# A change to a kernel

A Trainium2 kernel in raw Bass. Each change is traced through the code before it is run; then its result is given, and at the end why.

## The inputs

From the reference program:

~~~python
D_MODEL = 2048
BATCH = 1
SEQ = 256
DEPTH = 1
CHUNK = 64
CONV_WIDTH = D_MODEL
CONV_K = 3
SSM_WIDTH = D_MODEL // 2
SSM_GROUP = 16
SSM_GROUPS = SSM_WIDTH // SSM_GROUP
SSM_STATE = 64
DT_MIN = 0.001
DT_MAX = 0.1
RMS_EPS = 1e-6
_SIZES = (CONV_WIDTH, CONV_WIDTH, CONV_WIDTH, CONV_WIDTH,
          SSM_WIDTH, SSM_WIDTH,
          D_MODEL, D_MODEL)
N_IN = int(sum(_SIZES))
SPLITS = tuple(int(s) for s in np.cumsum(_SIZES)[:-1])
HEAD_DIM = 64
ATTN_WIDTH = D_MODEL // 2
RWKV_WIDTH = D_MODEL - ATTN_WIDTH
N_ATTN_HEADS = ATTN_WIDTH // HEAD_DIM
N_RWKV_HEADS = RWKV_WIDTH // HEAD_DIM
DILATED_PATTERNS = ((128, 1), (512, 4), (2048, 16))
REL_BUCKETS = 32
REL_MAX_DIST = 2048
RWKV_DECAY_RANK = max(32, int(round(1.8 * RWKV_WIDTH ** 0.5 / 32)) * 32)
RWKV_A_RANK = max(32, int(round(1.8 * RWKV_WIDTH ** 0.5 / 32)) * 32)
RWKV_GATE_RANK = max(32, int(round(0.6 * RWKV_WIDTH ** 0.8 / 32)) * 32)
IN_COLS = 3 * ATTN_WIDTH + RWKV_COLS
GN_EPS = 64e-5
def setup_inputs(seed=0):
    out = dict(first_inputs(seed))
    for name, value in second_inputs(seed + 1).items():
        if name != "x":
            out[name + "_2"] = value
    return out
def setup_inputs(seed=0):
    import zlib
    import numpy as np
    out = dict(_drawn_inputs(seed))
    spreads = {}
    factors = {'norm_g': 4.303,
     'a_re': 64.0,
     'a_im': 64.0,
     'log_dt': 64.0,
     'b_re': 64.0,
     'b_im': 64.0,
     'c_re': 64.0,
     'c_im': 64.0,
     'b_glu': 64.0,
     'rwkv_w_up_2': 2.884,
     'rwkv_a0_2': 3.196,
     'rwkv_k_k_2': 28.604,
     'rwkv_ln_w_2': 2.88,
     'rwkv_ln_b_2': 7.432}
    for name, (base, spread) in spreads.items():
        noise = np.random.default_rng([zlib.crc32(name.encode()), seed]).standard_normal(out[name].shape)
        drawn = base * np.exp(spread * noise) if base else spread * noise
        out[name] = __import__('jax').numpy.asarray(drawn.astype(out[name].dtype))
    for name, factor in factors.items():
        out[name] = (out[name] * factor).astype(out[name].dtype)
    return out
~~~

## The kernel

This version passes the check below. Parts that the changes do not touch are left out, as marked.

~~~python
import math
from contextlib import ExitStack
import numpy as np
import concourse.bass as bass
from concourse import mybir
F32 = mybir.dt.float32
F32R = mybir.dt.float32r
BF16 = mybir.dt.bfloat16
ALU = mybir.AluOpType
ACT = mybir.ActivationFunctionType
AX = mybir.AxisListType
P = 128
L = 256
D = 2048
KB = D // P
SSM = 1024
SB = SSM // P
STATE_TILES = 64 * 64 // P
TPB = STATE_TILES // SB
# ... lines 20 to 49 left out
PCOLS = {}
# ... lines 51 to 58 left out
CCOLS = {}
# ... lines 60 to 66 left out
class At:
    def __init__(self, c, m=0, i=None):
        self.c, self.m, self.i = c, m, i
    def __add__(self, k):
        return At(self.c + k, self.m, self.i)
    def v(self, k=0):
        return self.c + k if self.i is None else self.i * self.m + (self.c + k)
    def turns(self, ring, k=0):
        assert self.m % ring == 0
        n = self.c // ring + k
        return n if self.i is None else self.i * (self.m // ring) + n
class Links:
# ... lines 79 to 84 left out
    def wait(self):
        n = self.base + self.k
        self.eng.wait_ge(self.sem, n if self.i is None else self.i * self.per + n)
# ... lines 88 to 93 left out
def hybrid_kernel(nc, wmain, wdown, bst_dram, cst_dram, par_dram, const_dram, x_dram, lora_dram,
                  gup_dram, bias_dram, out_dram):
    ctx = ExitStack()
    with ctx:
        base = -(-nc.sbuf_base // 64) * 64
        ctx.enter_context(nc.sbuf_tensor("arena", [P, nc.sbuf_usable_end // 4 - base // 4 - 32], F32))
        K = 1024
        def at(name, offset, shape, dtype=F32):
            return nc.alloc_sbuf_tensor_at(name, [P, *shape], dtype, offset=base + offset)
        def sem(name):
            return ctx.enter_context(nc.semaphore(name))
# ... lines 105 to 108 left out
        par = at("par", 64 * K, [NPAR])
        const = at("const", 66 * K, [NCONST])
        small = 73 * K
        rstd = at("rstd", small, [L])
        rstd2 = at("rstd2", small + 1 * K, [L])
        acc = at("acc", small + 2 * K, [2, L])
        tz = at("tz", small + 4 * K, [2, L])
        gt = at("gt", small + 6 * K, [2, L])
        f = at("f_val", small + 8 * K, [2, L])
        tmp = at("tmp", small + 10 * K, [2, L])
        sq = at("sq", small + 12 * K, [2, L])
        gg = at("gg", small + 14 * K, [KB])
        phi = at("phi", small + 14 * K + 64, [STATE_TILES])
        rho = at("rho", small + 14 * K + 192, [STATE_TILES])
        work = small + 14 * K + 320
        def wk(name, kb, shape, dtype=F32):
            assert base + work + kb * K + 4 * int(np.prod(shape)) <= nc.sbuf_usable_end, name
            return at(name, work + int(kb * K), shape, dtype)
# ... lines 127 to 129 left out
        xs, xh, xl = hilo("xs", 0, KB)
        yas, yah, yal = hilo("yas", 32, KB)
        ug = at("u_then_gelu", 48 * K, [SB, L])
        szb = at("silu_zb", 56 * K, [SB, L])
        sga = wk("gate_a", 64, [KB, L])
        x0 = wk("x_first", 64, [KB, L])
        rawh, rawl = wk("x_raw_h", 80, [KB, L], F32R), at("x_raw_l", 48 * K, [KB, L], F32R)
        xsq = [wk("x_sq", 50, [4, L]), wk("x_sq_a", 54, [4, L]), wk("x_sq_b", 58, [4, L])]
        uraw = wk("u_raw", 98, [SB, L])
        sgb = wk("sig_gb", 80, [KB, L])
        vbuf = tz[:, 0, :]
        convv = sq[:, 0, :]
        convc = wk("conv_cgv", 119, [L + 2])
        ones0, eps0 = gt[:, 0, 0:P], gt[:, 1, 0:1]
        cosi = wk("cos_t", 80, [TPB, L])
# ... lines 145 to 155 stand in the diff
        cw = wk("c_work", 40, [2, STATE_TILES, 32])
        sv = {n: wk("s_" + n, 48 + i / 8, [STATE_TILES]) for i, n in enumerate(
            ["dt", "theta", "kk", "t0", "t1", "t2", "abs", "sin", "cos", "er", "den", "lr", "li",
             "kre", "kim", "nkim"])}
        ybs, ybh, ybl = hilo("ybs", 0, SB)
        yos, yoh, yol = hilo("yos", 48, SB)
        ms, mh, ml = hilo("ms", 0, KB)
        ns, nh, nl = hilo("ns", 32, KB)
# ... lines 164 to 176 left out
        pc = at("chunk_decay", small + 8 * K + 256, [8, NCH])
# ... lines 178 to 185 left out
        xv = at("x_chunk", small + 6 * K, [8, CH])
        state = wk("state", 62, [8, CH])
        gsb = [at("out_gate_a", small + 2 * K, [4, L]), wk("out_gate_b", 72, [4, L])]
# ... lines 189 to 198 left out
        main = ctx.enter_context(nc.psum_tensor("ps_main", [P, 4, 512], F32))
        aux = ctx.enter_context(nc.psum_tensor("ps_aux", [P, 4, 512], F32))
        def par_c(name, j):
            c, w = PCOLS[name]
            if isinstance(j, int):
                return par[:, c + j:c + j + 1]
            return par[:, bass.ds(j + c, 1)]
# ... lines 206 to 211 left out
        bank_free = [sem(f"bank_free{b}") for b in range(4)]
# ... lines 213 to 219 left out
        u_staged, ones_ready, c_prime, ga_copied, ga_sig = sem("u_staged"), sem("ones_ready"), sem("c_prime"), sem("ga_copied"), sem("ga_sig")
# ... lines 221 to 226 left out
        b_loaded, c_staged, turns_ready, frac_ready, trig_ready = (
            sem("b_loaded"), sem("c_staged"), sem("turns_ready"), sem("frac_ready"), sem("trig_ready"))
        bu_ready, bu_used, h_ready, h_used, y_used = sem("bu_ready"), sem("bu_used"), sem("h_ready"), sem("h_used"), sem("y_used")
# ... lines 230 to 250 left out
                             "pn_ready", "pt_mm", "pt_sb", "o_mm", "att_ready"))
        rwkv_ready, act_ready = sem("rwkv_ready"), sem("act_ready")
        out_ready = sem("out_ready")
        qk_free, bonus_out = [sem("qk_free0"), sem("qk_free1")], sem("bonus_out")
        wa_free, x3h_ready = [sem("wa_free0"), sem("wa_free1")], sem("x3h_ready")
        def down_width(u):
            return U if u < 5 else U // 2
# ... lines 258 to 267 stand in the diff
             "g2", "mt", "n", "sa", "y", "s"])}
        DV = {n: k + 1 for k, n in enumerate(
            ["n2t", "n4t", "w2", "w4", "w8", "qt", "t1", "gm0", "g1", "gm1", "sa", "nf", "w1", "s"])}
        AC = {n: k + 1 for k, n in enumerate(["n2", "vt", "n4", "n8", "bkt", "x", "q", "md", "q2", "mt", "y"])}
        MM_NEXT, DV_NEXT = ("g0", "g2", "n", "s"), ("gm0", "gm1", "nf", "w1", "s")
        A, B, C = [aux[:, 0], aux[:, 1]], [aux[:, 2], aux[:, 3]], [main[:, 2], main[:, 3]]
        OUT = {"n2": A, "n2t": C, "vt": B, "n4": A, "n4t": C, "w2": B, "n8": A, "w4": C, "bkt": B, "w8": A, "x": C,
               "qt": B, "q": A, "md": C, "q2": B, "g1": C, "mt": A, "n": C, "sa": B, "y": A}
        G0, G2, S = aux[:, 0:2, :], aux[:, 2:4, :], aux[:, 2, :]
        PART = (4, 4, 4, 2, 2)
        def steps(names, left_out, name, last):
            order = list(names)
            k, n = order.index(name), 1
# ... lines 281 to 285 left out
        def _(sp):
# ... lines 287 to 301 left out
            with sp.Fori(0, KB // 4) as i:
# ... lines 303 to 315 left out
        def _(pool):
            link = Links(pool, pool_link)
            pool.sem_inc(h_ready, GO)
            def scan_b(i):
                src = bst_dram[0] if isinstance(i, int) else bst_dram[bass.ds(i, 1)].rearrange("a p n -> p (a n)")
                pool.dma_start(bstage[:, :, :].rearrange("p a n -> p (a n)"), src).then_inc(b_loaded, 16)
            def scan_c(i):
                src = cp[:, 0, :, :, :].rearrange("p a b c -> p (a b c)") if isinstance(i, int) else (
                    cp[:, bass.ds(i, 1), :, :, :].rearrange("p z a b c -> p (z a b c)"))
                nc.gpsimd.tensor_copy(cstage[:, :, :, :].rearrange("p a b c -> p (a b c)"), src).then_inc(c_staged, 1)
            def scan_out(i, t):
                cb = cosi[:, t, :].unsqueeze(1).to_broadcast([P, 2, L])
                sb_ = sini[:, t, :].unsqueeze(1).to_broadcast([P, 2, L])
                pool.wait_ge(gs_ready, i * TPB + (t + 1))
# ... lines 330 to 338 stand in the diff
                if not last:
                    pool.wait_ge(h_ready, i * TPB + 2 + GO)
                scan_out(i, 2)
                scan_out(i, 3)
                if not last:
                    pool.wait_ge(bu_ready, i * TPB + TPB)
                    scan_b(i + 1)
                    pool.wait_ge(h_used, i * TPB + TPB + GO)
                    scan_c(i + 1)
            def c_part(part, a, b):
# ... lines 349 to 352 left out
                dst = cp[:, :, :, part, :].rearrange("p a b c -> p (a b) c")
                nc.gpsimd.tensor_tensor(dst, cw[:, 0, :, :], cw[:, 1, :, :], ALU.subtract).then_inc(c_prime, 1)
                pool.wait_ge(c_prime, part + 1)
# ... lines 356 to 369 left out
            pool.wait_ge(m_ready, KB)
# ... lines 371 to 386 left out
            with pool.Fori(1, PAIRS // 2) as i:
                for s in range(2):
                    pool.wait_ge(e_ready, i * 4 + (2 * s - 2 + GO))
# ... lines 390 to 392 left out
        def _(act):
            def split_hi(n, width=U):
                s = n.c % RING
                act.wait_ge(w_loaded[s], n.turns(RING, 1) * 16)
                if n.i is not None or n.c >= RING:
                    act.wait_ge(unit_used, n.v(1 - RING))
                nc.scalar.activation(whi[:, s, 0:width], raw[:, s, 0:width], ACT.Copy).then_inc(hi_ready, 1)
            def gate(func, out, k, g, bias=0.0):
                act.wait_ge(bank_free[g.c % 4], g.turns(4, 1))
                nc.scalar.activation(out, tz[:, k.c % 2, :], func, bias=bias).then_inc(gate_out, 1)
            for counted in (pt_sb, ga_copied):
                act.sem_inc(counted, GO)
# ... lines 405 to 426 left out
            def normal_hi(k):
                j0, j1 = PIECES[k]
                act.wait_ge(xn_ready, k + 1)
                nc.scalar.activation(xh[:, j0:j1, :], x0[:, j0:j1, :], ACT.Copy).then_inc(xhi_ready, 1)
            def finished(n):
                act.wait_ge(unit_used, n.v(1))
            def drain(func, out, src, g):
                return nc.scalar.activation(out, src, func).then_inc(bank_free[g.c % 4], 1)
            def bank(g):
                return main[:, g.c % 4, 0:L]
            def slot(t, j):
                return t[:, bass.ds(j, 1), :].rearrange("p a n -> p (a n)")
            n0, g0 = UNIT0["u"], BLOCK0["u"]
            for b in range(8):
                split_hi(At(n0 + 2 * b + 3))
                split_hi(At(n0 + 2 * b + 4))
                if b == 3:
                    act.wait_ge(ssq_ready, 1)
                    nc.scalar.activation(tmp[:, 0, :], aux[:, 3, 0:L], ACT.Sqrt, bias=eps0, scale=1.0 / D).then_inc(root_ready, 1)
# ... lines 446 to 451 left out
                drain(ACT.Copy, uraw[:, b, :], bank(At(g0 + b)), At(g0 + b))
# ... lines 453 to 470 left out
            for b in range(8):
# ... lines 472 to 475 left out
                drain(ACT.Silu, szb[:, b, :], bank(At(g0 + b)), At(g0 + b))
            def angles(i):
                c, _ = CCOLS["iota"]
                for t in range(TPB):
                    at_t = phi[:, i * TPB + t:i * TPB + t + 1] if isinstance(i, int) else phi[:, bass.ds(i * TPB + t, 1)]
                    ins = nc.scalar.activation(frac[:, t, :], const[:, c:c + L], ACT.Copy, scale=at_t)
                ins.then_inc(turns_ready, 1)
            def trig(i):
                act.wait_ge(frac_ready, i + 1)
                act.wait_ge(h_ready, i * TPB + GO)
# ... lines 486 to 490 left out
            def conv(i, i0, last=False):
                for p, kind in enumerate(KINDS):
                    q = p // 5
                    n, g = At(n0 + 20 * i0 + 2 * p, 20, i), At(g0 + 8 * i0 + conv_bank(p), 8, i)
# ... lines 495 to 501 left out
                    if p == 4 and not last:
                        act.wait_ge(bu_ready, i * TPB + TPB)
                        stage_u(i + 1)
                    if kind == "za":
                        finished(n + 1)
                        act.wait_ge(ya_ready, At(2 * i0 + q + 1, 2, i).v())
                        drain(ACT.Silu, gt[:, q, :], bank(g), g)
                    elif kind == "v":
                        finished(n + 1)
                        act.wait_ge(bank_free[(g.c - 3) % 4], At(g.c - 3, 8, i).turns(4, 1))
                        drain(ACT.Copy, vbuf, bank(g), g)
                    elif kind == "ga":
                        finished(n + 1)
                        j = 2 * i0 + q if i is None else i * 2 + (2 * i0 + q)
                        nc.scalar.activation(slot(sga, j) if i is not None else sga[:, j, :], aux[:, 3, 0:L], ACT.Copy)\
                            .then_inc(ga_copied, 1)
            def stage_u(i):
                nc.scalar.activation(ustage[:, :], slot(ug, i) if not isinstance(i, int) else ug[:, i, :], ACT.Copy)\
                    .then_inc(u_staged, 1)
            act.wait_ge(u_scaled, 1)
            stage_u(0)
            angles(0)
            trig(0)
            with act.Fori(0, SB - 1) as i:
# ... lines 526 to 530 left out
            for b in range(16):
                split_hi(At(n0 + 2 * b + 3))
                split_hi(At(n0 + 2 * b + 4))
                if b == 0:
                    act.wait_ge(y_used, SB + GO)
                    nc.scalar.activation(ug[:, :, :], ug[:, :, :], ACT.Gelu_apprx_tanh).then_inc(gelu_ready, 1)
                finished(At(n0 + 2 * b + 1))
                drain(ACT.Sigmoid, sgb[:, b, :], bank(At(g0 + b)), At(g0 + b))
                if b in (4, 5, 6, 7):
                    j = 4 * b - 16
                    nc.scalar.activation(sga[:, j:j + 4, :], sga[:, j:j + 4, :], ACT.Sigmoid).then_inc(ga_sig, 1)
            n0 = UNIT0["outa"]
            for b in range(16):
                split_hi(At(n0 + 2 * b + 3))
                split_hi(At(n0 + 2 * b + 4))
                if b in (2, 4, 6, 8):
# ... lines 547 to 549 left out
                    nc.scalar.activation(ybh[:, j:j + 2, :], ug[:, j:j + 2, :], ACT.Copy).then_inc(ybh_ready, 1)
            n0, g0 = UNIT0["glu"], BLOCK0["glu"]
            for b in range(8):
# ... lines 553 to 556 left out
                nc.scalar.activation(gt[:, b % 2, :], main[:, (g0 + b) % 4, 0:L], ACT.Sigmoid,
                                     bias=par_c("b_glu", b)).then_inc(bank_free[(g0 + b) % 4], 1)
            n0 = UNIT0["outb"]
            for b in range(16):
                split_hi(At(n0 + b + 3))
                act.wait_ge(f_ready, b + 1)
                nc.scalar.activation(mh[:, b, :], f[:, b % 2, :], ACT.Copy).then_inc(mh_ready, 1)
            n0 = UNIT0["wo"]
            with act.Fori(0, 4) as i:
                for b in range(4):
# ... lines 567 to 572 left out
                    nc.scalar.activation(sq[:, 1, :], xj, ACT.Square, scale=par_c("final_g", j)).then_inc(sq_ready, 1)
# ... lines 574 to 591 left out
            for b in range(24):
# ... lines 593 to 599 left out
                if 1 <= b <= 8:
# ... lines 601 to 603 left out
                    nc.scalar.activation(rs[:, j, :], kr[:, j, :], ACT.Square, scale=par_c("k_k", j)).then_inc(kk_ready, 1)
# ... lines 605 to 639 left out
            def values(p):
                act.wait_ge(vt_mm, p + 1 + GO)
# ... lines 642 to 671 left out
            def out_gate(c):
                act.wait_ge(gu_mm, 4 * (c // 2) + 4)
                half = gsb[c // 2]
                nc.scalar.activation(half[:, 2 * (c % 2):2 * (c % 2) + 2, :].rearrange("p j n -> p (j n)"),
                                     main[:, c % 2, :], ACT.Copy).then_inc(gate_sb, 1)
# ... lines 677 to 686 left out
            def variance(i):
                act.wait_ge(gn_mm, 2 * i + 2)
                nc.scalar.activation(grt[:, :, :].rearrange("p j n -> p (j n)"), aux[:, 2, :], ACT.Copy).then_inc(gn_var, 1)
# ... lines 690 to 694 left out
            def rwkv_high(i, t):
                act.wait_ge(gn_done, i + 1)
                nc.scalar.activation(rwh[:, :, t], vr[:, :, t], ACT.Copy).then_inc(rwh_ready, 1)
            out_gate(0)
            out_gate(1)
            def core(i, last):
                def copy(name, dst):
                    act.wait_ge(core_mm, i * len(MM) + MM[name] + GO)
# ... lines 703 to 710 left out
                act.wait_ge(core_mm, i * len(MM) + MM["vt"] + GO)
# ... lines 712 to 721 left out
                act.wait_ge(core_mm, i * len(MM) + MM["bkt"] + GO)
# ... lines 723 to 743 left out
                act.wait_ge(core_mm, i * len(MM) + MM["y"] + GO)
# ... lines 745 to 760 left out
            def x3_high(j):
                g = At(BLOCK0["woutb"] + j)
                act.wait_ge(bank_free[g.c % 4], g.turns(4, 1))
                nc.scalar.activation(x3h[:, j, :], x[:, j, :], ACT.Copy, scale=par_c("norm2", j)).then_inc(x3h_ready, 1)
# ... lines 765 to 784 left out
            def down(i, c=0, last=False):
                for b in range(4):
# ... lines 787 to 790 left out
                    act.wait_ge(res_ready, j + (KB + 1))
# ... lines 792 to 799 left out
        def _(dve):
            V = nc.vector
            link = Links(dve, dve_link)
            for counted in (bu_used, y_used, e_ready, att_ready):
                dve.sem_inc(counted, GO)
# ... lines 805 to 810 left out
            def bank(g):
                return main[:, g.c % 4, 0:L]
            def evac(ins, g):
                return ins.then_inc(bank_free[g.c % 4], 1)
# ... lines 815 to 819 left out
            def split_value(val, hi, lo, ready):
                link(V.tensor_copy(hi, val))
                V.tensor_tensor(lo, val, hi.bitcast(F32), ALU.subtract).then_inc(ready, 1)
            def blk(t, j):
                if isinstance(j, int):
                    return t[:, j, :]
                return t[:, bass.ds(j, 1), :].rearrange("p a n -> p (a n)")
# ... lines 827 to 857 left out
            V.tensor_tensor(xsq[0][:, 0:2, :], xsq[0][:, 0:2, :], xsq[0][:, 2:4, :], ALU.add).then_inc(xsq_summed, 1)
# ... lines 859 to 891 left out
            def scan_parameters(b):
                if b == 0:
# ... lines 894 to 898 left out
                    link(V.scalar_tensor_tensor(s["t0"], s["kk"], -PI_A, s["theta"], ALU.mult, ALU.add))
                    link(V.scalar_tensor_tensor(s["t1"], s["kk"], -PI_B, s["t0"], ALU.mult, ALU.add))
                    link(V.scalar_tensor_tensor(s["t2"], s["kk"], -PI_C, s["t1"], ALU.mult, ALU.add))
                    link(V.tensor_scalar(s["t2"], s["t2"], 1.0 / TWO_PI, 0.5, ALU.mult, ALU.min))
                    V.tensor_scalar(phi[:, :], s["t2"], -0.5, None, ALU.max).then_inc(s_dve, 1)
                if b == 3:
                    dve.wait_ge(s_act, 4)
                    link(V.tensor_tensor(s["t0"], rho[:, :], s["cos"], ALU.mult))
                    link(V.tensor_scalar(s["t0"], s["t0"], 1.0, None, ALU.subtract))
# ... lines 908 to 910 left out
                    link(V.tensor_tensor(s["den"], s["den"], s["t2"], ALU.add))
# ... lines 912 to 914 left out
                    link(V.tensor_tensor(s["kre"], s["t0"], s["lr"], ALU.mult))
                    link(V.tensor_tensor(s["t2"], s["t1"], s["li"], ALU.mult))
                    link(V.tensor_tensor(s["kre"], s["kre"], s["t2"], ALU.add))
                    link(V.tensor_tensor(s["kim"], s["t1"], s["lr"], ALU.mult))
                    link(V.tensor_tensor(s["t2"], s["t0"], s["li"], ALU.mult))
                    link(V.tensor_tensor(s["kim"], s["kim"], s["t2"], ALU.subtract))
                    V.tensor_scalar(s["nkim"], s["kim"], -1.0, None, ALU.mult).then_inc(scan_const, 1)
            n0 = At(UNIT0["zb"])
            for b in range(8):
                lead(n0 + 2 * b)
                scan_parameters(b)
                if b == 1:
                    dve.wait_ge(bank_free[3], 2)
                    V.tensor_tensor(ug[:, :, :], uraw[:, :, :], rstd[:, :].unsqueeze(1).to_broadcast([P, SB, L]), ALU.mult)\
                        .then_inc(u_scaled, 1)
            dve.wait_ge(c_prime, 2)
            def scan_in(i, t):
                if t == 0:
                    dve.wait_ge(trig_ready, i + 1)
# ... lines 934 to 940 stand in the diff
                dve.wait_ge(h_ready, i * TPB + max(t - 1, 0) + GO)
                g = gs[t % 2]
                V.tensor_tensor(g[:, 0, :], m1[:, 0, :], m2[:, 1, :], ALU.add)
                link(V.tensor_tensor(g[:, 1, :], m1[:, 1, :], m2[:, 0, :], ALU.subtract))
                r = rho[:, bass.ds(i * TPB + t, 1)].to_broadcast([P, L])
                V.tensor_tensor_scan(g[:, 0, :], r, g[:, 0, :], 0.0, ALU.mult, ALU.add)
                V.tensor_tensor_scan(g[:, 1, :], r, g[:, 1, :], 0.0, ALU.mult, ALU.add).then_inc(gs_ready, 1)
            n0, g0 = UNIT0["conv"], BLOCK0["conv"]
            CONV_LINKS = 15
            def fractions(i):
                dve.wait_ge(turns_ready, i + 1)
                link(V.tensor_scalar(whole_turns[:, :, :], frac[:, :, :], ROUND, ROUND, ALU.add, ALU.subtract))
                V.tensor_tensor(frac[:, :, :], frac[:, :, :], whole_turns[:, :, :], ALU.subtract).then_inc(frac_ready, 1)
            def conv(i, i0=0, last=False):
                for p, kind in enumerate(KINDS):
                    q = p // 5
                    n, g = At(n0 + 20 * i0 + 2 * p, 20, i), At(g0 + 8 * i0 + conv_bank(p), 8, i)
                    k = i0 if i is None else i
                    j = k * 2 + q
                    lead(n)
                    if kind == "cg":
                        dve.wait_ge(bank_free[(g.c - 1) % 4], At(g.c - 1, 8, i).turns(4, 1))
                        finished(n + 1)
                        evac(V.tensor_tensor(convc[:, 2:L + 2], bank(g), vbuf, ALU.mult), g)
                        dve.wait_ge(bank_free[g.c % 4], g.turns(4, 1))
                        link(V.tensor_scalar(tmp[:, 0, :], convc[:, 0:L], par_c("conv0", j), None, ALU.mult))
                        link(V.scalar_tensor_tensor(convv, convc[:, 1:L + 1], par_c("conv1", j), tmp[:, 0, :],
                                                    ALU.mult, ALU.add))
                        link(V.scalar_tensor_tensor(tmp[:, 0, :], convc[:, 2:L + 2], par_c("conv2", j), convv,
                                                    ALU.mult, ALU.add))
                    elif kind == "bg":
                        finished(n + 1)
                        evac(V.tensor_tensor(convv, bank(g), tmp[:, 0, :], ALU.mult), g)
                        dve.wait_ge(bank_free[g.c % 4], g.turns(4, 1))
                        dve.wait_ge(bank_free[(g.c - 3) % 4], At(g.c - 3, 8, i).turns(4, 1))
                        link(V.tensor_tensor(f[:, 0, :], convv, gt[:, q, :], ALU.mult))
                        split_value(f[:, 0, :], blk(yah, j), blk(yal, j), ya_ready)
                    if p in SCAN_IN:
                        scan_in(k, SCAN_IN.index(p))
                    if p == 8 and not last:
                        fractions(k + 1)
                dve.wait_ge(h_used, k * TPB + TPB + GO)
                V.scalar_tensor_tensor(blk(ug, k), blk(ug, k), par_c("d_skip", k), aux[:, 2, 0:L], ALU.mult, ALU.add)\
                    .then_inc(y_used, 1)
            fractions(0)
            with dve.Fori(0, SB - 1) as i:
                link.loop(i, CONV_LINKS)
                conv(i)
            link.done(SB - 1)
            conv(None, SB - 1, True)
            n0 = At(UNIT0["gb"])
            for b in range(16):
                lead(n0 + 2 * b)
            n0, g0 = At(UNIT0["outa"]), BLOCK0["outa"]
            for b in range(16):
# ... lines 996 to 999 left out
                evac(V.tensor_tensor(sga[:, b, :], sga[:, b, :], bank(At(g0 + b)), ALU.mult), At(g0 + b))
                if b in (3, 5, 7, 9):
                    j = b - 3
                    dve.wait_ge(ybh_ready, j // 2 + 1)
                    V.tensor_tensor(ybl[:, j:j + 2, :], ug[:, j:j + 2, :], ybh[:, j:j + 2, :].bitcast(F32), ALU.subtract)\
                        .then_inc(yb_ready, 1)
                if b in (10, 12):
                    j = 2 * b - 20
                    link(V.tensor_tensor(szb[:, j:j + 4, :], szb[:, j:j + 4, :], ug[:, j:j + 4, :], ALU.mult))
            n0, g0 = UNIT0["glu"], BLOCK0["glu"]
            for b in range(8):
                split_lo(At(n0 + b + 3))
                dve.wait_ge(bank_free[(g0 + b) % 4], (g0 + b) // 4 + 1)
                link(V.tensor_tensor(f[:, b % 2, :], szb[:, b, :], gt[:, b % 2, :], ALU.mult))
                split_value(f[:, b % 2, :], yoh[:, b, :], yol[:, b, :], yo_ready)
            def mixed_lo(j):
                dve.wait_ge(mh_ready, j + 1)
                V.tensor_tensor(ml[:, j, :], f[:, j % 2, :], mh[:, j, :].bitcast(F32), ALU.subtract).then_inc(m_ready, 1)
            n0, g0 = UNIT0["outb"], BLOCK0["outb"]
            for b in range(16):
# ... lines 1020 to 1023 left out
                dve.wait_ge(bank_free[g.c % 4], g.turns(4, 1))
                V.tensor_tensor(f[:, b % 2, :], tmp[:, 0, :], sga[:, b, :], ALU.add).then_inc(f_ready, 1)
# ... lines 1026 to 1034 left out
            with dve.Fori(0, 4) as i:
                link.loop(i, 4)
                for b in range(4):
# ... lines 1038 to 1042 left out
                    dve.wait_ge(bank_free[g.c % 4], g.turns(4, 1))
                    gj = gg[:, bass.ds(j, 1)]
                    V.tensor_scalar(blk(nh, j), xj, gj, None, ALU.mult).then_inc(res_ready, 1)
# ... lines 1046 to 1057 left out
            for b in range(3):
# ... lines 1059 to 1072 left out
                dve.wait_ge(bank_free[g.c % 4], g.turns(4, 1))
# ... lines 1074 to 1082 left out
            V.tensor_scalar(gg[:, 0:8], par[:, c:c + 8], -1.0, 1.0, ALU.mult, ALU.add).then_inc(affine_par, 1)
            for b in range(24):
# ... lines 1085 to 1087 left out
                dve.wait_ge(bank_free[g.c % 4], g.turns(4, 1))
                link(V.tensor_tensor(tmp[:, 0, :], zs[:, 0:L], zs[:, 1:L + 1], ALU.subtract))
                V.scalar_tensor_tensor(zr[:, b, :], tmp[:, 0, :], par_c("mix_rkv", b), zs[:, 1:L + 1],
                                       ALU.mult, ALU.add).then_inc(rkv_out, 1)
# ... lines 1092 to 1098 left out
                if b == 10:
                    dve.wait_ge(decay_sum, 1)
                    V.tensor_tensor(sw[:, :, :], br[:, :, :], sw[:, :, :], ALU.subtract).then_inc(decay_excl, 1)
# ... lines 1102 to 1138 left out
            def scores(p):
# ... lines 1140 to 1142 left out
                for h in range(2):
                    dve.wait_ge(bias_ready, p + 1)
                    dve.wait_ge(sc_mm, p + 1)
                    V.scalar_tensor_tensor(eb[:, h, :], main[:, 2 + h, 0:384], -ATTN_SCALE, biasb[:, r, h, :],
                                           ALU.mult, ALU.subtract).then_inc(e_ready, 1)
                    dve.wait_ge(e_ready, 2 * p + h + 1 + GO)
# ... lines 1149 to 1158 left out
            def outputs(p):
# ... lines 1160 to 1162 left out
                V.tensor_tensor(attl[:, p, :], o, atth[:, p, :].bitcast(F32), ALU.subtract).then_inc(att_ready, 1)
            n0 = UNIT0["qkv"]
            for b in range(24):
                step(At(n0), b)
                s, c = divmod(b, 3)
                if c == 0 and s >= 2:
                    dve.wait_ge(vt_mm, s - 1 + GO)
                    dve.wait_ge(sc_mm, s - 1)
                V.tensor_tensor(qkv[:, 3 * (s % 2) + c, :], main[:, b % 2, 0:L], rstd[:, :], ALU.mult).then_inc(qk_free[b % 2], 1)
# ... lines 1172 to 1210 left out
            masked_products(0, main[:, 0:2, :], grs[0]).then_inc(gr_taken, 1)
# ... lines 1212 to 1217 left out
            V.tensor_tensor(mat["w"][:, :, :], mat["nt"][:, :, :], eye, ALU.add).then_inc(core_start, 1)
# ... lines 1219 to 1230 left out
            def group_out(i):
# ... lines 1232 to 1238 left out
                V.tensor_tensor(t, t, sw[:, :, tokens(i)], ALU.add).then_inc(gn_done, 1)
# ... lines 1240 to 1247 left out
            def wout_add():
# ... lines 1249 to 1251 left out
                V.tensor_tensor(x[:, j, :], x[:, j, :], main[:, j % 2, 0:L], ALU.add).then_inc(wa_free[j % 2], 1)
                added[0] += 1
            def chunk(i, last=False):
                def mm(name):
                    dve.wait_ge(core_mm, i * len(MM) + MM[name] + GO)
# ... lines 1257 to 1337 left out
            def x3_lo(j):
                dve.wait_ge(x3h_ready, j + 1)
                V.scalar_tensor_tensor(blk(x3l, j), blk(x, j), par_c("norm2", j), blk(x3h, j).bitcast(F32),
                                       ALU.mult, ALU.subtract).then_inc(in_ready, 1)
            def x3_sum(j, b):
                dve.wait_ge(sq_ready, j + (KB + 1))
# ... lines 1344 to 1357 left out
            def ffn(i):
                for b in range(4):
# ... lines 1360 to 1367 left out
                    else:
                        k = At(b // 2, 2, i)
                        evac(V.tensor_tensor(tmp[:, 0, :], bank(g), rstd[:, :], ALU.mult), g)
                        dve.wait_ge(bank_free[g.c % 4], g.turns(4, 1))
# ... lines 1372 to 1382 left out
            def down(i, c=0, last=False):
                for b in range(4):
# ... lines 1385 to 1391 left out
                    V.tensor_tensor(xj, xj, bank(g), ALU.add).then_inc(res_ready, 1)
                    dve.wait_ge(res_ready, j + (KB + 1))
                    dve.wait_ge(sq_ready, j + (2 * KB + 1))
                    evac(V.tensor_tensor(acc[:, 0, :], acc[:, 0, :], sq[:, 0, :], ALU.add), g)
                    dve.wait_ge(bank_free[g.c % 4], g.turns(4, 1))
# ... lines 1397 to 1407 left out
        def _(pe):
            for counted in (h_used, vt_mm, core_mm):
                pe.sem_inc(counted, GO)
# ... lines 1411 to 1423 left out
            def bank(g):
                return main[:, g.c % 4, 0:L]
            def free(g):
                if g.i is not None or g.c >= 4:
                    pe.wait_ge(bank_free[g.c % 4], g.turns(4))
            def whole(n, out, xs_, split=None):
                unit(n, out, xs_, 0, 8, True, False, split)
                unit(n + 1, out, xs_, 8, 8, False, True, split)
            def column(n, g, xs_, split=None):
                free(g)
                whole(n, bank(g), xs_, split)
            n0, g0 = UNIT0["u"], BLOCK0["u"]
            free(At(g0))
            for half in range(2):
                s = half
                pe.wait_ge(lo_ready, half + 1)
                for k in range(8 * half, 8 * half + 8):
# ... lines 1441 to 1443 left out
                    nc.tensor.matmul(bank(At(g0)), whi[:, s, w], rawh[:, k, :], start=(k == 0), stop=False)
                    nc.tensor.matmul(bank(At(g0)), whi[:, s, w], rawl[:, k, :], start=False, stop=False)
                    ins = nc.tensor.matmul(bank(At(g0)), wlo[:, s, w], rawh[:, k, :], start=False, stop=(k == KB - 1))
                ins.then_inc(unit_used, 1)
            for b in range(1, 8):
                column(At(n0 + 2 * b), At(g0 + b), (rawh, rawl))
                if b == 2:
                    pe.wait_ge(ones_ready, 1)
                    pe.wait_ge(xsq_summed, 1)
                    for k in range(2):
                        ins = nc.tensor.matmul(aux[:, 3, 0:L], ones0, xsq[0][:, k, :], start=(k == 0), stop=(k == 1))
                    ins.then_inc(ssq_ready, 1)
            pe.wait_ge(xs_ready, len(PIECES))
# ... lines 1457 to 1494 stand in the diff
                        whole(n, aux[:, 3, 0:L], xs)
                    else:
                        column(n, At(g0 + conv_bank(p), 8, i), xs)
            n0, g0 = UNIT0["gb"], BLOCK0["gb"]
            with pe.Fori(0, 4) as i:
                for b in range(4):
                    column(At(n0 + 2 * b, 8, i), At(g0 + b, 4, i), xs)
            n0, g0 = UNIT0["outa"], BLOCK0["outa"]
            pe.wait_ge(ya_ready, KB + 2)
            with pe.Fori(0, 4) as i:
                for b in range(4):
                    column(At(n0 + 2 * b, 8, i), At(g0 + b, 4, i), yas)
            n0, g0 = UNIT0["glu"], BLOCK0["glu"]
            for b in range(8):
                free(At(g0 + b))
                unit(At(n0 + b), bank(At(g0 + b)), ybs, 0, 8, True, True, (yb_ready, 0, 2) if b == 0 else None)
            n0, g0 = UNIT0["outb"], BLOCK0["outb"]
            with pe.Fori(0, 4) as i:
                for b in range(4):
                    free(At(g0 + b, 4, i))
                    unit(At(n0 + b, 4, i), bank(At(g0 + b, 4, i)), yos, 0, 8, True, True, (yo_ready, 0) if b == 0 else None)
# ... lines 1516 to 1519 left out
            def norm_total(n, w):
                pe.wait_ge(acc_ready, n - 1)
                nc.tensor.matmul(aux[:, 3, 0:w], cst("ones"), acc[:, :, :].rearrange("p a n -> p (a n)")[:, 0:w],
                                 start=True, stop=True).then_inc(norm_sum, 1)
            n0, g0 = UNIT0["lora"], BLOCK0["lora"]
            for b in range(3):
                g = At(g0 + b)
                free(g)
                unit(At(n0 + 2 * b), bank(g), ns, 0, 8, True, False, (in_ready, 0) if b == 0 else None)
                if b == 0:
                    norm_total(2, 2 * L)
                unit(At(n0 + 2 * b + 1), bank(g), ns, 8, 8, False, True, (in_ready, 0) if b == 0 else None)
# ... lines 1532 to 1559 left out
            def pair_scores(p):
# ... lines 1561 to 1564 left out
                pe.wait_ge(e_ready, 2 * p + GO)
# ... lines 1566 to 1570 left out
            def pair_values(p):
                if p >= 2:
                    pe.wait_ge(att_ready, p - 1 + GO)
# ... lines 1574 to 1577 left out
            def pair_probs(p):
                pe.wait_ge(pn_ready, 2 * p + 2)
                pe.wait_ge(pt_sb, p + GO)
# ... lines 1581 to 1584 left out
            def pair_output(p):
                pe.wait_ge(pt_sb, p + 1 + GO)
# ... lines 1587 to 1592 left out
            for g in range(BLOCK0["qkv"] - 3, BLOCK0["qkv"] - 1):
                pe.wait_ge(bank_free[g % 4], g // 4 + 1)
            n0 = UNIT0["qkv"]
            for b in range(24):
# ... lines 1597 to 1600 left out
                if b == 3:
                    for g in (BLOCK0["qkv"] - 4, BLOCK0["qkv"] - 1):
                        pe.wait_ge(bank_free[g % 4], g // 4 + 1)
# ... lines 1604 to 1644 left out
            with_a_and_r(0, 0, main[:, 0:2, :]).then_inc(core_pre, 1)
            pair_probs(PAIRS - 1)
            with_a_and_r(0, 1, main[:, 2:4, :]).then_inc(core_pre, 1)
# ... lines 1648 to 1663 left out
            pe.wait_ge(att_ready, PAIRS + GO)
# ... lines 1665 to 1803 left out
            for b in range(2):
                pe.wait_ge(wa_free[b], KB // 2)
# ... lines 1806 to 1834 left out
def _stream(w_in, w_out_a, w_glu, w_out_b, w_o, w_in_2, w_out_2, w_gate_up):
    def blk(start, j):
        return slice(start + j * P, start + (j + 1) * P)
    v, bg, cg, za, u, zb, ga, gb = (0, 2048, 4096, 6144, 8192, 9216, 10240, 12288)
# ... lines 1839 to 1881 left out
def _constants():
    c = np.zeros((P, NCONST), np.float32)
    def put(name, a):
        at, w = CCOLS[name]
# ... lines 1886 to 1907 left out
def _layout(a):
# ... lines 1909 to 1924 left out
    def put(name, v):
        at, w = PCOLS[name]
# ... lines 1927 to 1967 left out
~~~

## The check

Each version is built for the chip and then run in the instruction-level simulator with its race detector on. The run must end, and the outputs must be finite and agree with the reference within bounds. A version can fail by a data race, a semaphore race, a deadlock, NaN or inf, wrong values, a read of memory that it has not written, or a refusal by the build. The simulator fills memory that was never written with NaN and refuses most reads of bytes that still belong to an earlier tile.

## Change 1, to the kernel above

~~~diff
--- before.py
+++ after.py
@@ -145,11 +145,11 @@
         sini = wk("sin_t", 84, [TPB, L])
         turn = wk("turns", 88, [TPB, L])
         frac = wk("turn_frac", 92, [TPB, L])
-        bstage, ustage = wk("b_stage", 96, [2, P]), wk("u_stage", 97, [L])
+        bstage, ustage = at("b_stage", small + 5 * K, [2, P]), at("u_stage", small + 1 * K, [L])
         m1, m2, whole_turns = wk("m1", 100, [2, L]), wk("m2", 102, [2, L]), wk("whole_turns", 100, [TPB, L])
         gs = [wk("g_scan", 104, [2, L]), acc]
         o1, o2 = turn[:, 0:2, :], turn[:, 2:4, :]
-        hs = wk("h_state", 106, [2, 2, L])
+        hs = [wk("h_state_a", 106, [2, 2, L]), wk("h_state_b", 96, [2, 2, L])]
         cstage = wk("c_stage", 110, [TPB, 2, 32])
         cp = wk("c_prime", 111, [SB, TPB, 2, 32])
         craw = wk("c_raw", 32, [2, STATE_TILES, 32])
@@ -258,10 +258,14 @@
         def hrow(h):
             return slice(64 * h, 64 * h + 64)
         GO = 1
-        SCAN_BU, SCAN_IN, SCAN_Y = (0, 3), (0, 1, 4, 5), (5, 9)
+        SCAN_BU, SCAN_IN, SCAN_Y = 0, (0, 1, 4, 5), 9
         KINDS = ("za", "v", "cg", "bg", "ga") * 2
         def conv_bank(p):
             return p - p // 5
+        def bu_at(t):
+            if t < 2:
+                return aux[:, t, :].rearrange("p (a n) -> p a n", a=2)
+            return main[:, 2 * t - 4:2 * t - 2, L:2 * L]
         PIECES = ((0, 2), (2, 4), (4, 8), (8, 12), (12, 16))
         MM = {n: k + 1 for k, n in enumerate(
             ["n2", "n2t", "vt", "n4", "n4t", "w2", "n8", "w4", "bkt", "w8", "x", "qt", "q", "md", "q2", "g0", "g1",
@@ -330,9 +334,11 @@
                 pool.wait_ge(h_ready, i * TPB + t + GO)
                 nc.gpsimd.tensor_tensor(o1, gs[t % 2][:, :, :], cb, ALU.mult)
                 link(nc.gpsimd.tensor_tensor(o2, gs[t % 2][:, :, :], sb_, ALU.mult))
-                pool.wait_ge(h_used, (i * TPB if t < 2 else i * TPB + (t - 1)) + GO)
-                nc.gpsimd.tensor_tensor(hs[:, t % 2, 0, :], o1[:, 0, :], o2[:, 1, :], ALU.subtract)
-                nc.gpsimd.tensor_tensor(hs[:, t % 2, 1, :], o1[:, 1, :], o2[:, 0, :], ALU.add).then_inc(h_ready, 1)
+                if t == 0:
+                    pool.wait_ge(h_used, i * TPB + GO)
+                h = hs[t // 2]
+                nc.gpsimd.tensor_tensor(h[:, t % 2, 0, :], o1[:, 0, :], o2[:, 1, :], ALU.subtract)
+                nc.gpsimd.tensor_tensor(h[:, t % 2, 1, :], o1[:, 1, :], o2[:, 0, :], ALU.add).then_inc(h_ready, 1)
             def scan_block(i, last=False):
                 scan_out(i, 0)
                 scan_out(i, 1)
@@ -934,7 +940,7 @@
                 dve.wait_ge(bu_ready, i * TPB + (t + 1))
                 cb = cosi[:, t, :].unsqueeze(1).to_broadcast([P, 2, L])
                 sb_ = sini[:, t, :].unsqueeze(1).to_broadcast([P, 2, L])
-                bu = aux[:, t % 2, :].rearrange("p (a n) -> p a n", a=2)
+                bu = bu_at(t)
                 V.tensor_tensor(m1[:, :, :], bu, cb, ALU.mult)
                 V.tensor_tensor(m2[:, :, :], bu, sb_, ALU.mult).then_inc(bu_used, 1)
                 dve.wait_ge(bu_used, i * TPB + (t + 1) + GO)
@@ -1457,38 +1463,35 @@
             n0, g0 = UNIT0["zb"], BLOCK0["zb"]
             for b in range(8):
                 column(At(n0 + 2 * b), At(g0 + b), xs)
-            def scan_bu(i, pair):
-                t0 = 2 * pair
-                if pair == 0:
-                    pe.wait_ge(b_loaded, i * 16 + 16)
-                    pe.wait_ge(u_staged, i + 1)
-                pe.wait_ge(bu_used, i * TPB + t0 + GO)
+            def scan_bu(i):
+                pe.wait_ge(b_loaded, i * 16 + 16)
+                pe.wait_ge(u_staged, i + 1)
+                pe.wait_ge(bu_used, i * TPB + GO)
                 for part in range(2):
-                    for t in (t0, t0 + 1):
+                    for t in range(TPB):
                         rows = slice(32 * t, 32 * t + 32)
-                        ins = nc.tensor.matmul(aux[:, t % 2, part * L:(part + 1) * L], bstage[rows, part, :], ustage[rows, :],
+                        ins = nc.tensor.matmul(bu_at(t)[:, part, :], bstage[rows, part, :], ustage[rows, :],
                                                start=True, stop=True, tile_position=(32 * t, 0))
                         if part == 1:
                             ins.then_inc(bu_ready, 1)
-            def scan_y(i, pair):
-                t0 = 2 * pair
-                if pair == 0:
-                    pe.wait_ge(c_staged, i + 1)
-                    pe.wait_ge(y_used, i + GO)
-                pe.wait_ge(h_ready, i * TPB + (t0 + 2) + GO)
+            def scan_y(i):
+                pe.wait_ge(c_staged, i + 1)
+                pe.wait_ge(y_used, i + GO)
+                pe.wait_ge(h_ready, i * TPB + TPB + GO)
                 for part in range(2):
-                    for t in (t0, t0 + 1):
-                        ins = nc.tensor.matmul(aux[32 * t:32 * t + 32, 2, 0:L], cstage[:, t, part, :], hs[:, t % 2, part, :],
+                    for t in range(TPB):
+                        ins = nc.tensor.matmul(aux[32 * t:32 * t + 32, 2, 0:L], cstage[:, t, part, :],
+                                               hs[t // 2][:, t % 2, part, :],
                                                start=(part == 0), stop=(part == 1), tile_position=(0, 32 * t))
                         if part == 1:
                             ins.then_inc(h_used, 1)
             n0, g0 = UNIT0["conv"], BLOCK0["conv"]
             with pe.Fori(0, SB) as i:
                 for p, kind in enumerate(KINDS):
-                    if p in SCAN_BU:
-                        scan_bu(i, SCAN_BU.index(p))
-                    if p in SCAN_Y:
-                        scan_y(i, SCAN_Y.index(p))
+                    if p == SCAN_BU:
+                        scan_bu(i)
+                    if p == SCAN_Y:
+                        scan_y(i)
                     n = At(n0 + 2 * p, 20, i)
                     if kind == "ga":
                         pe.wait_ge(ga_copied, i * 2 + p // 5 + GO)
~~~

### Trace

1. The hunks in order.
   - Buffers: `bstage` moves from work+96K to `small + 5 * K` (1 KiB). `ustage` moves from work+97K to `small + 1 * K` (1 KiB). `hs` becomes a list: work+106K and work+96K, 4 KiB each.
   - `SCAN_BU` becomes 0 and `SCAN_Y` becomes 9. `bu_at(t)` maps t=0,1 to `aux` banks 0,1, t=2 to `main[:, 0:2, L:2L]` and t=3 to `main[:, 2:4, L:2L]`.
   - Pool `scan_out`: the `h_used` wait is kept only for t=0, and the target is `hs[t // 2]`.
   - DVE `scan_in`: reads `bu_at(t)`.
   - PE: `scan_bu` and `scan_y` each run once per trip over four tiles. Semaphores touched: `bu_used`, `bu_ready`, `h_ready`, `h_used`, `b_loaded`, `u_staged`, `c_staged`, `y_used`.

2. Moved staging buffers. `tz` occupies small+4K to small+6K, so `bstage` is the bytes of `tz[:, 1, :]`. The conv uses `vbuf = tz[:, 0, :]`, which is the other KiB. `ustage` is the bytes of `rstd2`, while the printed conv-phase multiply uses `rstd`. `ustage` is written by `stage_u` and `bstage` by `scan_b`, under the same names PE reads, and the `u_staged` and `b_loaded` waits remain. The first `scan_b` call and the uses of `rstd2` are in omitted lines. No printed line conflicts.

3. `hs[1]` at work+96K to work+100K. It ends where `m1` starts (100K). Its upper 2 KiB overlap `uraw` (98K to 106K), whose printed last reader is the multiply that increments `u_scaled` in the zb phase. Pool writes `hs[1]` only after `gs_ready` reaches 3, which DVE produces later in its own stream. `sgb` and `frac` end at 96K, so neither overlaps. The old staging bytes at 96K and 97K are no longer used for staging. Closed.

4. Does one `h_used` wait cover four writes? At trip i, t=0 waits `i * TPB + GO`. For i=1 that is 5: the initial 1 plus four increments from trip 0, one for each t after its part-1 matmul. All four slots have been consumed, and t=1..3 follow in Pool's program after that wait. Each t has its own slot within the trip. Closed.

5. Deadlock check, trip 0.
   - PE at p=0 waits `b_loaded` 16, `u_staged` 1 and `bu_used` 1, then gives four `bu_ready`.
   - DVE does t=0,1 at p=0,1 and t=2,3 at p=4,5. Its `h_ready` waits are 1, 1, 2, 3, supplied by Pool after `gs_ready` 1, 2.
   - PE at p=9 waits `h_ready` 5, which Pool reaches after t=3.
   - ACT at p=4 waits `bu_ready` 4, already given at p=0.
   - Trip 1: PE waits `bu_used` 5, given at DVE p=5 of trip 0. The `i * TPB` counts of trip 7 run the same with offset 28; ACT's p=4 wait is absent there (`not last`).
   
   No cycle appears in the printed waits.

6. Accumulation bits. The new `start=True` in a `main` bank clears the whole bank's bits for its quadrants. Is a conv group open then? `scan_bu` stands before the p=0 column, and p=9 writes `aux[:, 3, 0:L]`, so no group in `main` is open. Each bu matmul is a complete single group, and later conv starts clear bits, not data. Values survive. In `scan_y` the four column tiles use separate quadrants of `aux` bank 2, so their starts do not clear one another. Four row tiles in `scan_bu` write `aux` 0, `aux` 1, `main` 0 and `main` 2 for part 0, and `aux` 0, `aux` 1, `main` 1 and `main` 3 for part 1: no bank is shared between row tiles. Closed.

7. Operand legality. DVE reads one PSUM tensor, `[P, 2, 256]` with a step of 512, together with one SBUF tensor. Each matmul output is 256 fp32 inside one bank. Legal.

8. Who else uses the `main` banks while bu t=2,3 lives there? `bank(g)` is `main[:, g.c % 4, 0:L]`, so the conv columns occupy the first half of the same 2 KiB banks. Bytes do not overlap. The Trainium skill's PSUM page, however, says two engines accessing one bank and quadrant at once collide even at disjoint columns, and that the guard must be by bank. So every PE write to a `main` bank must be ordered against the DVE reads of t=2 and t=3.

9. Test of the t=2 read. `conv_bank(p)` gives 0,1,2,3 for p=0..3 and 4,5,6,7 for p=5..8. Taking `g0` as a multiple of 4, p=5 writes bank 0. DVE reads `main[:, 0:2, L:2L]` at p=4, after `lead(n)`. Before p=5, PE does `free(g)`, which waits for `bank_free[0]` at a count met by ACT's p=0 drain. The t=2 read increments `bu_used`, but PE waits on `bu_used` only in `scan_bu`, once per trip, at `i * TPB + GO`. The removed code was where PE waited for `bu_used` at t0=2.

10. Could the weight splits order it? The body of `lead` is omitted; ACT's matching calls are `split_hi(... + 3)` and `+ 4`. On that pattern p=4 (units 8, 9) prepares units 11 and 12, and p=3 prepares 9 and 10. PE's p=5 column uses units 10 and 11. Unit 10 is ready before DVE even enters p=4, and unit 11 is ready from the `lead(n)` that stands ahead of `scan_in`. So PE can write bank 0 at p=5 before or during DVE's t=2 read. PE's `ga_copied` wait concerns ACT, not this DVE read. Nothing printed closes it.

11. The opposite side: `scan_bu(i+1)` writes `main` banks 0..3 with no `free` call. DVE drains p=8 (bank 3) with `evac(V.tensor_tensor(convv, bank(g), ...), g)`. Before it PE has waited for `bu_used` of t=3 (DVE p=5), `h_ready` 4 tiles, and unit 19, prepared by the p=8 `lead`, still ahead of that evacuation. So the p=8 read in bank 3 is unordered with the next trip's t=3 write, though about 48 matmuls of p=9 lie between in time. For trip 0, `u_staged` follows the ACT zb drains in ACT's strict FIFO, so that entry is covered.

12. The t=3 read at p=5 covers banks 2 and 3. PE p=7 writes bank 2 with units 14 and 15. Unit 14 comes from p=5's `lead`, ahead of `scan_in`; only unit 15 needs p=6. The same gap exists here, with more time between. Any ACT access to banks 0 and 1, such as the p=5 drain in bank 0, is also tied to DVE's t=2 read only through unit 11.

13. Weighing. Counts, slots, bits and operands close. What remains is PE and DVE in one PSUM bank and quadrant with no semaphore between them: p=5 against t=2 is closest in time, and p=8's drain against the next `scan_bu` is a second case. The bytes are disjoint, so values would stand if only bytes were tracked; the check names a PSUM bank conflict as a race. The forecast is a data race of that kind, with a pass as the alternative should the detector compare bytes only.

Verdict before the run: it fails with a data race (chance of passing: 33 in 100).

### Result

The version failed with a data race.

~~~text
PsumBankConflict: PSUM bank conflict (core 0): DVE READ(ps_main) and the earlier PE WRITE(ps_main) both use PSUM bank 0, partitions 0-31, and nothing orders them: the earlier instruction is PE instruction #1031 and engine DVE is only synchronized with PE instructions through #994.
Prior Instruction I-6851 :  PE Matmult out=[dt.float32@ps_main_set:[[2048, 128], [1, 256]]] in=[dt.float32r@xs_66_set+1024:[[8192, 128], [1, 256]], dt.float32r@w_hi_50_set+2560:[[4096, 128], [1, 128]]] start_tensor_calc=False stop_tensor_calc=False tile_size=(128, 128) tile_position=(0, 0) 
Current Instruction I-3175 : DVE TensorTensor wait:S[bu_ready]>=R[DVE_tmp_3072] out=[dt.float32@m1_86_set:[[512, 128], [1, 512]]] in=[dt.float32@ps_main_set+256:[[2048, 128], [512, 2], [1, 256]], dt.float32@cos_t_80_set+512:[[1024, 128], [0, 2], [1, 256]]] op=AluOpType.mult 
~~~

## Trying a fix

Step 9 found this: the DVE t=2 read, `ps_main_set+256` with `cos_t` +512, against the p=5 column, whose first unit is `w_hi` slot 2, PE #1031 in bank 0. Steps 11 and 12 name the matching gaps before `scan_bu(i+1)` and p=7. All need PE waits.

~~~diff
--- before.py
+++ after.py
@@ -1468,4 +1468,6 @@
                 pe.wait_ge(u_staged, i + 1)
                 pe.wait_ge(bu_used, i * TPB + GO)
+                for b in range(4):
+                    free(At(BLOCK0["conv"] + b, 8, i))
                 for part in range(2):
                     for t in range(TPB):
@@ -1493,4 +1495,6 @@
                     if p == SCAN_Y:
                         scan_y(i)
+                    if p in (5, 7):
+                        pe.wait_ge(bu_used, i * TPB + (p + 1) // 2 + GO)
                     n = At(n0 + 2 * p, 20, i)
                     if kind == "ga":
~~~

PE now waits for three `bu_used` increments of the trip before p=5 and four before p=7, so t=2 and t=3 are read before their banks are rewritten. The four `free` calls put the p=5 to p=8 drains before the next `scan_bu`. No cycle shows: DVE reaches t=2 with unit 8 finished and t=3 with unit 10. The risk left is a hidden fault in the moved staging buffers or an unprinted line. Chance of passing: 84 in 100.

The patched version passed the check.

The run confirms that the race is gone and that the waits do not deadlock; the patched version was not run on a chip. It is a cure: bu stays in `main`. It gives up PE's p=5 and p=7 columns running beside the DVE reads. No run tested the p=7 wait or the `free` calls alone. The forecast's units 8 and 10 rest on the left-out `lead`.

## Why change 1 failed

A PSUM guard goes by bank and partitions, not by bytes: that is the rule of the message and of the Trainium skill's PSUM page. Before the change `free` was enough for `main`, because bu lay only in `aux` banks 0 and 1, and PE waited on `bu_used` before each pair. A chip is exposed too: the page reports `PSUM_COLLISION` and wrong read data when such accesses overlap in time.

The trace in hindsight. The forecast was right. Steps 8 to 10 decided it: bank rather than byte, `free(g)` satisfied by p=0, and units 10 and 11 available without the t=2 read.

Three side remarks were false, and none touches the forecast. Step 2 speaks of a printed conv-phase multiply that uses `rstd`, but no printed line of the conv phase reads `rstd`: the multiply that does is the one on `uraw` in the zb loop, which increments `u_scaled`. Step 12 ties any ACT access to banks 0 and 1 to the t=2 read only through unit 11, but ACT's p=6 drain of bank 1 waits for unit 13, which on step 10's pattern comes from p=5's `lead`, after that read. Step 13 says that the check names a PSUM bank conflict, but the check as printed names only data races in general.

Steps 10 to 12 inferred the omitted `lead` from ACT's `split_hi` calls; step 9 assumed `g0` a multiple of 4. The message fits both. The further pairs, p=8's evacuation against the next `scan_bu` and p=7 against t=3, were never reported by a run. The patched version orders them together with the reported pair, so its pass does not show that either would have failed alone.

To carry over. When a change moves a matmul result into the free half of a PSUM bank another stream writes, check that its write and its reads are each ordered, directly or through a chain of waits, against every access by another engine to the same bank and quadrant; disjoint columns give no protection.
